# A change to a kernel

A Trainium2 kernel in raw Bass. Each change is traced through the code before it is run; then its result is given, and at the end why.

## The inputs

From the reference program:

~~~python
D_MODEL = 1024
BATCH = 1
SEQ = 1024
DEPTH = 1
DEC_BATCH = 8
DEC_SEQ = 8
PAST_LEN = 1024
PAGE_SIZE = 128
D_CONV = D_MODEL // 2
CONV_WIDTH = 3
N_HEADS = 8
HEAD_DIM = 64
D_ATT = N_HEADS * HEAD_DIM
D_FF = 4 * D_MODEL
Q_BLOCK = 128
RMS_EPS = 1e-6
SB_BIAS_INIT = -8.0
SPLIT_POINTS = (D_CONV, 2 * D_CONV, 3 * D_CONV,
                3 * D_CONV + D_ATT, 3 * D_CONV + 2 * D_ATT, 3 * D_CONV + 3 * D_ATT,
                3 * D_CONV + 3 * D_ATT + D_MODEL)
D_IN = 3 * D_CONV + 3 * D_ATT + 2 * D_MODEL
kernel_name = "hybrid_shortconv_stickbreaking_step"
_drawn_inputs = setup_inputs
def setup_inputs(seed: int = 0) -> dict:
    key = jax.random.key(seed)
    ks = jax.random.split(key, 20)
    n_pages = PAST_LEN // PAGE_SIZE
    n_used = DEC_BATCH * n_pages
    n_pool = n_used + n_used // 4
    f32 = jnp.float32
    x_prompt = jax.random.normal(ks[0], (BATCH, SEQ, D_MODEL), f32)
    x_sample = jax.random.normal(ks[1], (DEC_BATCH, DEC_SEQ, D_MODEL), f32)
    cache_k = jax.random.normal(ks[2], (DEPTH, n_pool, PAGE_SIZE, N_HEADS, HEAD_DIM), f32)
    cache_v = jax.random.normal(ks[3], (DEPTH, n_pool, PAGE_SIZE, N_HEADS, HEAD_DIM), f32)
    state_conv = jax.random.normal(ks[4], (DEPTH, DEC_BATCH, CONV_WIDTH - 1, D_CONV), f32)
    page_table = jax.random.permutation(ks[5], n_pool)[:n_used].astype(jnp.int32).reshape(DEC_BATCH, n_pages)
    norm1_w = 1.0 + 0.02 * jax.random.normal(ks[6], (DEPTH, D_MODEL), f32)
    w_in = jax.random.normal(ks[7], (DEPTH, D_MODEL, D_IN), f32) * D_MODEL ** -0.5
    conv_w = jax.random.normal(ks[8], (DEPTH, CONV_WIDTH, D_CONV), f32) * CONV_WIDTH ** -0.5
    w_proj_conv = jax.random.normal(ks[9], (DEPTH, D_CONV, D_MODEL), f32) * D_CONV ** -0.5
    w_proj_attn = jax.random.normal(ks[10], (DEPTH, D_ATT, D_MODEL), f32) * D_ATT ** -0.5
    att_bias = SB_BIAS_INIT + 0.1 * jax.random.normal(ks[16], (DEPTH, N_HEADS), f32)
    w_out = jax.random.normal(ks[11], (DEPTH, D_MODEL, D_MODEL), f32) * D_MODEL ** -0.5
    norm2_w = 1.0 + 0.02 * jax.random.normal(ks[12], (DEPTH, D_MODEL), f32)
    w_up = jax.random.normal(ks[13], (DEPTH, D_MODEL, D_FF), f32) * D_MODEL ** -0.5
    w_down = jax.random.normal(ks[14], (DEPTH, D_FF, D_MODEL), f32) * D_FF ** -0.5
    norm_f_w = 1.0 + 0.02 * jax.random.normal(ks[15], (D_MODEL,), f32)
    return {"x_prompt": x_prompt, "x_sample": x_sample, "cache_k": cache_k, "cache_v": cache_v,
            "state_conv": state_conv, "page_table": page_table, "norm1_w": norm1_w, "w_in": w_in,
            "conv_w": conv_w, "w_proj_conv": w_proj_conv, "w_proj_attn": w_proj_attn,
            "att_bias": att_bias, "w_out": w_out,
            "norm2_w": norm2_w, "w_up": w_up, "w_down": w_down, "norm_f_w": norm_f_w}
def setup_inputs(seed=0):
    import zlib
    import numpy as np
    out = dict(_drawn_inputs(seed))
    spreads = {}
    factors = {'cache_k': 5.94,
     'cache_v': 4.694,
     'w_proj_attn': 4.687,
     'att_bias': 8.0,
     'norm2_w': 3.39,
     'norm_f_w': 2.846}
    for name, (base, spread) in spreads.items():
        noise = np.random.default_rng([zlib.crc32(name.encode()), seed]).standard_normal(out[name].shape)
        drawn = base * np.exp(spread * noise) if base else spread * noise
        out[name] = __import__('jax').numpy.asarray(drawn.astype(out[name].dtype))
    for name, factor in factors.items():
        out[name] = (out[name] * factor).astype(out[name].dtype)
    return out
~~~

## The kernel

This version passes the check below. Parts that the changes do not touch are left out, as marked.

~~~python
from contextlib import ExitStack
import collections
import concourse.bass as bass
from concourse import mybir
F32 = mybir.dt.float32
F32R = mybir.dt.float32r
I32 = mybir.dt.int32
ALU = mybir.AluOpType
ACT = mybir.ActivationFunctionType
P = 128
EPS = 1e-6
Z_MAX = 40.0
MASKED = -1e30
Q, K, V, C, U, B = range(6)
GRAN = 4
N_CONST = 2
N_COLS_IN = 6
N_EARLY, N_STEPS = 5, 78
CONV_STEPS = 7
def ds(start, size):
    return bass.ds(start, size)
def hybrid_layer(nc, x_prompt, x_sample, cache_k, cache_v, state_conv, page_table, norm1_w, w_in, conv_w,
                 w_proj_conv, w_proj_attn, att_bias, w_out, norm2_w, w_up, w_down, norm_f_w,
                 y_prompt, y_sample, k_prompt, v_prompt, conv_prompt, k_sample, v_sample, conv_sample):
    _, SEQ, D = x_prompt.shape
    NSEQ, NEW, _ = x_sample.shape
    _, N_POOL, PAGE, NH, HD = cache_k.shape
    N_PAGES = page_table.shape[1]
    DC = state_conv.shape[3]
    D_FF = w_up.shape[2]
    SMP = NSEQ * NEW
    NTOK = SEQ + SMP
    KT = D // P
    NB = SEQ // P
    NPAIR = NH * HD // P
    PAST = N_PAGES * PAGE
    KEYS = PAST + SMP
    NQ = D_FF // D
    NITER = NSEQ // 2
    assert PAGE == P and 2 * HD == P and DC == NPAIR * P and NB == 8 and PAST == 8 * P and 2 * NEW * NSEQ == P
    CH = [(0, 364), (364, 728), (728, NTOK)]
    COL = {Q: 3 * DC, K: 3 * DC + D // 2, V: 3 * DC + D, C: DC, U: 2 * DC, B: 0}
    COL_GC, COL_GA = 3 * DC + 3 * NH * HD, 3 * DC + 3 * NH * HD + D
# ... lines 44 to 54 left out
    def rows(w):
        return w.rearrange("o (k p) n -> p (o k) n", p=P)
    win, wpc, wpa, wo, wup, wdn = map(rows, (w_in, w_proj_conv, w_proj_attn, w_out, w_up, w_down))
    ctx = ExitStack()
    with ctx:
        cursor = [(nc.sbuf_base + 31) // 32 * 32]
        def place(name, shape, dt, at=None):
            size = 4
            for n in shape[1:]:
                size *= n
            off = cursor[0] if at is None else at
            if at is None:
                cursor[0] += (size + 31) // 32 * 32
            return nc.alloc_sbuf_tensor_at(name, shape, dt, offset=off)
# ... lines 69 to 75 left out
        N_OLD = 2 * NSEQ
        N_END = 2 + 2 * NSEQ
        AT_CW = NPAIR * N_OLD
        AT_W2 = AT_CW + 3 * NPAIR
        N_COL = AT_W2 + KT
        cols = place("cols", [P, N_COL - AT_CW], F32)
# ... lines 82 to 89 left out
        WIDE = KT * NTOK
# ... lines 91 to 97 left out
        br = place("br", [P, WIDE], F32)
# ... lines 99 to 105 left out
        CW = 364
# ... lines 107 to 109 left out
        CWB = -(-4 * CW // 32) * 32
        XIN = r4 + 4 * NTOK + CWB
# ... lines 112 to 115 left out
        END = max(XIN + 4 * (NB + 1) * P, r4 + 4 * CWB + 4 * NTOK, r4 + 8 * NTOK)
        assert END <= nc.sbuf_usable_end
        gb = [place(f"gb{s}", [P, NTOK], F32, r3 + s * 4 * NTOK) for s in range(KT)]
        gates = nc.dram_tensor("gates", [2 * KT, P, NTOK], F32, kind="Internal").ap()
        NY = 3
# ... lines 121 to 128 left out
        NV = 2 + SEQ + NSEQ * (2 + NEW)
        NZ, NT = 4, 2
        kh = place("kh", [P, NTOK], F32R)
        vcu = place("vcu", [P, NV], F32)
# ... lines 133 to 146 left out
        TILE = 4 * NEW
# ... lines 148 to 159 left out
        def f32(t):
            return t.bitcast(F32)
        def blocks(t, n=P):
            return t.rearrange("p (k n) -> p k n", n=n)
        ps = ctx.enter_context(nc.psum_tensor("ps", [P, 8 * 512], F32))
        X_BANK = [2 + 2 * (b % 3) for b in range(NB + 1)]
        def bank(b, a=0, e=512):
            return ps[:, b * 512 + a:b * 512 + e]
        ZB, TURN, AVB = 3, 5, 7
        SUM = (2, 7)
        credits = []
        def sem(name, credit=0):
            s = ctx.enter_context(nc.semaphore(name))
            if credit:
                credits.append((s, credit))
            return s
# ... lines 176 to 201 left out
        cols_in, cols_turned, cols_made = sem("cols_in"), sem("cols_turned"), sem("cols_made")
        pad_made, conv_step = sem("pad_made"), sem("conv_step")
        ends_made, ends_turned, end_rows_made, ends_out = (sem(n) for n in ("ends_made", "ends_turned", "end_rows_made", "ends_out"))
        page_in = [sem(f"page_in{s}") for s in range(4)]
# ... lines 206 to 230 left out
        f_turned, f_squared, f_root, f_rec, y_made = (sem(n) for n in ("f_turned", "f_squared", "f_root", "f_rec", "y_made"))
        y_out = [sem(f"y_out{s}") for s in range(NY)]
        UNITS = 2 * NB
        UNIT = [(h, t) for top in range(NB - 1, 0, -2) for h in range(2) for t in (top, top - 1)]
        def width(u):
            return (UNIT[u][1] + 1) * P
        def groups(u):
            n = width(u) // P
            return [(a, min(a + GRAN, n)) for a in range(0, n, GRAN)]
        def has(u):
            return 0 <= u < UNITS
        def is_pair_end(u):
            return has(u) and u % 2 == 1
        order = []
        def unit_slot(i, n, fill):
            if has(n + 1):
                order.append(("logits", i, n + 1))
            if has(n):
                order.append(("softplus", i, n))
            if has(n - 1):
                order.append(("suffix", i, n - 1))
            if has(n - 3):
                order.extend(("low", i, n - 3, j) for j in range(len(groups(n - 3))))
            if has(n + 1):
                order.append(("cap", i, n + 1))
            if has(n - 1):
                order.append(("weights", i, n - 1))
            if is_pair_end(n - 4):
                order.append(("out", i, n - 4))
            fill()
            if is_pair_end(n - 3):
                order.extend(("av", i, n - 3, j) for j in range(len(groups(n - 3))))
            if has(n - 2):
                order.extend(("turn", i, n - 2, j) for j in range(len(groups(n - 2))))
        FIRST, LAST = 2, UNITS + 3
        TAIL = UNITS - 1
        N_LATE = 8
        AHEAD = 0.95
        def work(n):
            return 4 * P + sum(width(u) for u in (n + 1, n - 1, n - 2, n - 3) if has(u))
        def nothing():
            pass
        def head_pair(i):
            dense = iter([(k, c) for k in range(6) for c in range(3)])
            late, taps = [], []
            upto = TAIL - 1
            total = sum(work(n) for n in range(FIRST, upto + 1))
            def dense_step():
                order.append(("dense", i, *next(dense)))
            def dense_halves(n):
                if taps:
                    order.append(taps.pop(0))
                seen = sum(work(m) for m in range(FIRST, n + 1))
                while n >= FIRST and len(late) < 2 * N_LATE and seen * 2 * N_LATE >= (len(late) + 1) * total * AHEAD:
                    half = len(late) % 2
                    chunk = next(dense) if half == 0 else late[-1][2:]
                    late.append((("first_half", "second_half")[half], i, *chunk))
                    if late[-1][0] == "first_half" and chunk == (B, 1):
                        order.extend(taps)
                        taps.clear()
                    order.append(late[-1])
                    if late[-1][0] == "first_half" and chunk == (B, 0):
                        taps.extend(("conv", i, w) for w in range(3))
            for n in range(5):
                dense_step()
                if i:
                    unit_slot(i - 1, TAIL + n, nothing)
            dense_step()
            dense_step()
            order.append(("k_out", i, 0))
            unit_slot(i, -1, nothing)
            dense_step()
            order.extend([("k_out", i, 1), ("k_out", i, 2)])
            unit_slot(i, 0, nothing)
            dense_step()
            order.append(("v_out", i, 0))
            unit_slot(i, 1, nothing)
            dense_step()
            order.extend([("v_out", i, 1), ("v_out", i, 2)])
            for n in range(FIRST, upto + 1):
                unit_slot(i, n, lambda: dense_halves(n))
            assert next(dense, None) is None and not taps
        N_GATE = 2 * 3 * 2 * KT
        gate_half = iter([("gate", t, c, half) for t in range(2 * KT) for c in range(3) for half in range(2)])
        def gate_chunk():
            order.append(next(gate_half))
            order.append(next(gate_half))
        for i in range(NPAIR):
            head_pair(i)
        for n in range(TAIL, LAST + 1):
            gate_chunk()
            unit_slot(NPAIR - 1, n, nothing)
        order.append(("p1_end",))
        order.extend(("load", "k", 0, g) for g in range(GRAN))
        BEGIN = 2 * (LAST + 1 - TAIL) + 3
        starts = [BEGIN, BEGIN + 10, BEGIN + 27, BEGIN + 44]
        chain = [starts[1], starts[2], starts[3], starts[3] + 17]
        beside = collections.defaultdict(list)
        for j in range(NITER):
            for t in range(4 * GRAN):
                h = starts[j] + (t // 2 if j == 0 else t)
                beside[h].append(("page", j, t))
# ... lines 333 to 337 left out
        for j in range(NITER):
# ... lines 339 to 341 left out
            at = chain[j]
            beside[at].extend([("s_new", j), ("s_cap", j)])
            beside[at + 1].append(("s_softplus", j))
            beside[at + 2].append(("s_suffix", j))
# ... lines 346 to 358 left out
        for h in range(2 * (LAST + 1 - TAIL), N_GATE):
            order.append(next(gate_half))
            order.extend(beside.pop(h, ()))
        assert not beside
        S_TURNS = [e for e in order if e[0] in ("page", "s_turn_w", "s_new", "s_out")]
        s_no = {e: n for n, e in enumerate(S_TURNS)}
        TURNS = [e for e in order if e[0] in ("k_out", "v_out", "turn")]
        turn_no = {e: n for n, e in enumerate(TURNS)}
        W_TURNS = [e for e in order if e[0] == "turn"]
        w_no = {e: n for n, e in enumerate(W_TURNS)}
        AVS = [e for e in order if e[0] == "av"]
        av_no = {e: n for n, e in enumerate(AVS)}
        assert UNITS % NZ == 0
        def both_turned(u, j):
            return av_no[("av", u[0], u[1] | 1, j)]
        N_DENSE = 18
        P1_DENSE = NPAIR * N_DENSE
        def chunk_read(eng, i, k, c):
            if k in (V, C):
                eng.wait_ge(dense_copied, i * 6 + 3 * (k - V) + c + 1)
            else:
                eng.wait_ge(dense_free, i * 12 + 3 * (k if k < V else k - 2) + c + 1 + 3)
        def bank_free(eng, i, k, c):
            if k == Q:
                eng.wait_ge(dense_free, i * 12 + c + 1)
            else:
                chunk_read(eng, i, k - 1, c)
        def by_dve(t):
            return t % 2 == 1
        def kct_copied(eng, j, t):
            if by_dve(t):
                eng.wait_ge(kct_dve, j * (2 * GRAN) + (t + 1) // 2)
            else:
                eng.wait_ge(kct_act, j * (2 * GRAN) + t // 2 + 1)
        def kct_free(eng, j, t):
            group = j * GRAN + t // GRAN
            if group >= 2:
                eng.wait_ge(logits_done, group - 1)
        def key_use(j):
            return 0 if j == 0 else 2 * j - 1
        def value_use(j):
            return 2 * NITER - 1 if j == NITER - 1 else 2 * j + 2
        def gate_no(e):
            return 3 * e[1] + e[2]
        def apart(eng):
            eng.sem_inc(passed, 1)
        def p1_over(eng):
            eng.wait_ge(o_made, NPAIR * NB)
            eng.wait_ge(dense_free, 12 * NPAIR + 3)
            eng.wait_ge(turned_used, len(AVS))
            for s in range(2):
                eng.wait_ge(stage_out[s], 48 * NPAIR + 1)
        block = ctx.enter_context(nc.Block())
        @block.sync
        def _(sp_):
            def weight_tile(slot, views, wait):
                sp_.wait_ge(w_split, wait)
                apart(sp_)
                dst = blocks(raw[slot])
                for half, view in enumerate(views):
                    sp_.dma_start(dst[:, half * 4:half * 4 + 4, :], view).then_inc(raw_in[slot], 16)
            def halves(w, k0, col):
                return [w[:, k0 + 4 * s:k0 + 4 * s + 4, ds(col, P)] for s in range(2)]
            sp_.dma_start(w1b[:, :], norm1_w.to_broadcast([P, D])).then_inc(w1_in, 16)
            for b in range(0, NB, 2):
                sp_.dma_start(blocks(xr, D)[:, b:b + 2, :], xp[:, b:b + 2, :]).then_inc(x_in[b // 2], 16)
            sp_.dma_start(xr[0:SMP, NB * D:(NB + 1) * D], xs).then_inc(x_in[NB // 2], 16)
            def store_rows(i, tile, j):
                s = (3 * (tile == V) + j) % 2
                sp_.wait_ge(stage_made, i * 6 + 3 * (tile == V) + j + 1)
                apart(sp_)
                prompt, sample = kv_out[tile]
                if j < 2:
                    sp_.dma_start(prompt[:, j * GRAN:(j + 1) * GRAN, ds(i * P, P)], blocks(stage[s])).then_inc(stage_out[s], 16)
                else:
                    sp_.dma_start(sample[:, ds(i * P, P)], stage[s][0:SMP, 0:P]).then_inc(stage_out[s], 16)
            def in_tile(n):
                if n < 6 * NPAIR:
                    i, k = n // 6, n % 6
                    weight_tile(n % 2, halves(win, 0, i * P + COL[k]), n + 1)
                elif n < 6 * NPAIR + 2 * KT:
                    f, k = divmod(n - 6 * NPAIR, 2)
                    weight_tile(n % 2, halves(win, 0, f * P + (COL_GC, COL_GA)[k]), n + 1)
                else:
                    f = n - 6 * NPAIR - 2 * KT
                    weight_tile(n % 2, [wpc[:, 0:4, ds(f * P, P)], wpa[:, 0:4, ds(f * P, P)]], n + 1)
            def page_group(j, g, src, use):
                numbers = [sp_.value_load(pages[0:1, ds(j * (2 * N_PAGES) + g * GRAN + n, 1)]) for n in range(GRAN)]
                for n, page in enumerate(numbers):
                    sp_.dma_start(cache[g][:, n * NPAIR * P:(n + 1) * NPAIR * P].rearrange("p (o n) -> p o n", o=1),
                                  src[ds(page, 1), :, :].rearrange("o p n -> p o n")).then_inc(page_in[g], 16)
            def gate_store(t):
                sp_.wait_ge(gate_free, 3 * t + 3)
                apart(sp_)
                sp_.dma_start(gates[t], gst[t % 2][:, :]).then_inc(gate_out[t % 2], 16)
            in_tile(Q)
            in_tile(K)
            for e in order:
                if e[0] in ("dense", "first_half") and e[3] == 0:
                    in_tile(e[1] * 6 + e[2] + 2)
                elif e[0] == "k_out":
                    store_rows(e[1], K, e[2])
                elif e[0] == "v_out":
                    store_rows(e[1], V, e[2])
                elif e[0] == "gate":
# ... lines 464 to 541 left out
            def step(ins):
                steps[0] += 1
                ins.then_inc(const_step, 1)
                pool.wait_ge(const_step, steps[0])
# ... lines 546 to 553 left out
            def split(t2, s, used):
                pool.wait_ge(raw_in[s], t2 * 32 + 32)
                if used is not None:
                    pool.wait_ge(*used)
                apart(pool)
                g.tensor_copy(wh[s][:, :], raw[s][:, :]).then_inc(w_hi, 1)
                return s
            def split_lo(s, t):
                pool.wait_ge(w_hi, t + 1)
                apart(pool)
                g.tensor_tensor(wl[s][:, :], raw[s][:, :], f32(wh[s][:, :]), ALU.subtract).then_inc(w_split, 1)
# ... lines 565 to 567 left out
            def cap_of(n):
                return ones[:, n * NEW:(n + 1) * NEW]
# ... lines 570 to 591 left out
            def in_tile(n, used):
                split(n // 2, n % 2, used)
                split_lo(n % 2, n)
# ... lines 595 to 609 left out
        def _(pe):
            mm, tr = nc.tensor.matmul, nc.tensor.transpose
            def product(out, w, lo_w, ks, mov_h, mov_l, cols, first=True, last=True):
                n = len(ks)
                for a, k in enumerate(ks):
                    x = slice(k * NTOK + cols[0], k * NTOK + cols[1])
                    for m, (lhs, rhs) in enumerate(((w, mov_h), (w, mov_l), (lo_w, mov_h))):
                        ins = mm(out, lhs[:, k * P:(k + 1) * P], rhs[:, x], start=(first and a == 0 and m == 0),
                                 stop=(last and a == n - 1 and m == 2))
                return ins
            def width_of(c):
                return CH[c][1] - CH[c][0]
# ... lines 622 to 635 left out
            def turn_bank(e):
                n = turn_no[e]
                if n >= 2:
                    was = TURNS[n - 2]
                    if was[0] == "turn":
                        pe.wait_ge(tl_made, w_no[was] + 1)
                    else:
                        pe.wait_ge(stage_made, was[1] * 6 + 3 * (was[0] == "v_out") + was[2] + 1)
                return TURN + n % 2
            def s_turn_bank(e):
# ... lines 646 to 657 left out
            def own_queries(n, p):
                return qblk[:, (n * NPAIR + p) * TILE:(n * NPAIR + p + 1) * TILE]
# ... lines 660 to 834 left out
            base = 6 * NPAIR + 3 * KT + 2
            def plain_tile(slot, tile_no, first_step, mov_h, mov_l, ready=None):
                pe.wait_ge(w_split, tile_no)
                for c in range(3):
                    pe.wait_ge(step_free, first_step + c + 1)
                    if ready is not None:
                        pe.wait_ge(ready[0], ready[1] + c)
                    product(bank(3 * slot + c, 0, width_of(c)), wh[slot], wl[slot], range(KT), mov_h, mov_l, CH[c]).then_inc(step_done, 1)
# ... lines 843 to 845 left out
                def turn_x(g):
                    n = 3 * f + g
                    pe.wait_ge(xt_free, n + 1)
                    for b in range(GRAN * g, min(GRAN * g + GRAN, NB + 1)):
                        m = P if b < NB else SMP
                        ins = tr(bank(6 + n % 2, (b % GRAN) * P, (b % GRAN) * P + m), xin[0:m, b * P:(b + 1) * P], ident[0:m, 0:m])
                    ins.then_inc(xt_turned, 1)
# ... lines 853 to 894 left out
        def _(act):
            A = nc.scalar.activation
# ... lines 897 to 904 left out
            def root(b):
                n, r = (P if b < NB else SMP), stat[b]
                act.wait_ge(x_in[b // 2], 16)
                if b == 0:
                    act.wait_ge(const_step, N_EARLY)
                else:
                    act.wait_ge(x_squared, b)
                A(sq0[0:n, :], xr[0:n, b * D:(b + 1) * D], ACT.Square, accum_out=r[0:n, 0:1]).then_inc(x_squared, 1)
                act.wait_ge(x_squared, b + 1)
                A(r[0:n, 1:2], r[0:n, 0:1], ACT.Sqrt, scale=1.0 / D, bias=eps[0:n, 0:1]).then_inc(x_root, 1)
            root(0)
            root(1)
            act.wait_ge(cols_turned, 1)
            A(ends[:, 0:AT_CW], bank(0, 0, AT_CW), ACT.Copy).then_inc(cols_made, 1)
            A(cols[:, :], bank(0, AT_CW, N_COL), ACT.Copy).then_inc(cols_made, 1)
            for b in range(NB + 1):
                if b + 2 <= NB:
                    root(b + 2)
                n, at = (P if b < NB else SMP), X_BANK[b] * 512
                act.wait_ge(x_turned, b + 1)
                A(blocks(xh, NTOK)[:, :, b * P:b * P + n], blocks(ps[:, at:at + D])[:, :, 0:n], ACT.Copy).then_inc(xh_done, 1)
            act.wait_ge(xl_done, NB + 1)
            act.wait_ge(consts_in, 16 * N_CONST)
            def evac(i, d):
                k, (a, z) = d // 3, CH[d % 3]
                if k == Q:
                    z = min(z, SEQ)
                if k in (Q, K):
                    act.wait_ge(dense_done, i * N_DENSE + d + 1)
                    A((qh, kh)[k][:, a:z], bank(d % 3, 0, z - a), ACT.Copy, scale=HD ** -0.5 if k == Q else 1.0).then_inc(evac_hi, 1)
                elif k == V:
                    if d % 3 == 0:
                        act.wait_ge(dense_free, i * 12 + 3)
                    act.wait_ge(dense_done, i * N_DENSE + d + 1)
                    A(vcu[:, a:z], bank(d % 3, 0, z - a), ACT.Copy).then_inc(dense_copied, 1)
                elif k == C:
                    act.wait_ge(dense_done, i * N_DENSE + d + 1)
                    apart(act)
                    A(br[:, ds(i * NTOK + a, z - a)], bank(d % 3, 0, z - a), ACT.Copy).then_inc(dense_copied, 1)
            def gate_evac(d):
                t, (a, z) = d // 3, CH[d % 3]
                if d % 3 == 0 and t >= 2:
                    act.wait_ge(gate_out[t % 2], 16 * (t // 2))
                act.wait_ge(gate_done, d + 1)
                A(gst[t % 2][:, a:z], bank(d % 2, 0, z - a), ACT.Copy).then_inc(gate_free, 1)
            act.preload_act_table_set("natural_log_exp_and_others")
            for e in order:
                if e[0] in ("dense", "first_half"):
                    d = e[1] * N_DENSE + 3 * e[2] + e[3]
                    if d > 0:
                        evac((d - 1) // N_DENSE, (d - 1) % N_DENSE)
                elif e[0] == "gate":
                    d = gate_no(e)
                    if e[3] == 0:
                        if d == 0:
                            evac(NPAIR - 1, N_DENSE - 1)
                        else:
                            gate_evac(d - 1)
                elif e[0] in ("k_out", "v_out"):
                    i = e[1]
                    m = 3 * (e[0] == "v_out") + e[2]
                    s = m % 2
                    act.wait_ge(turn_full, turn_no[e] + 1)
                    act.wait_ge(stage_out[s], i * 48 + 16 * (m // 2) + 1)
                    if m >= 5:
                        act.wait_ge(v_made, i * 3 + m - 4)
                    n, w = (P, 512) if e[2] < 2 else (SMP, P)
                    tb = (TURN + turn_no[e] % 2) * 512
                    A(stage[s][0:n, 0:w], ps[0:n, tb:tb + w], ACT.Copy).then_inc(stage_made, 1)
                elif e[0] == "softplus":
                    _, i, u = e
                    act.wait_ge(zc_ready, i * UNITS + u + 1)
                    A(sp[u % 2][:, 0:width(u)], zc[u % NZ][:, 0:width(u)], ACT.Exp).then_inc(exp_done, 1)
                    act.wait_ge(exp_done, i * UNITS + u + 1)
                    A(sp[u % 2][:, 0:width(u)], sp[u % 2][:, 0:width(u)], ACT.Ln, bias=1.0).then_inc(sp_made, 1)
                elif e[0] == "weights":
                    _, i, u = e
                    act.wait_ge(arg_made, i * UNITS + u + 1)
                    A(zc[u % NZ][:, 0:width(u)], zc[u % NZ][:, 0:width(u)], ACT.Exp).then_inc(w_made, 1)
                elif e[0] == "turn":
                    _, i, u, j = e
                    a, z = groups(u)[j]
                    n = both_turned((i, u), j)
                    x = UNIT[u][1] % 2 * P
                    act.wait_ge(turn_full, turn_no[e] + 1)
                    if u % 2 == 0 and n >= NT:
                        act.wait_ge(turned_used, n - NT + 1)
                    A(blocks(th[n % NT], 2 * P)[:, 0:z - a, x:x + P], blocks(bank(TURN + turn_no[e] % 2, 0, (z - a) * P)),
                      ACT.Copy).then_inc(th_made, 1)
                elif e[0] == "out":
                    _, i, u = e
# ... lines 996 to 999 left out
                    r, o = slice(h * HD, h * HD + HD), slice(HD - h * HD, 2 * HD - h * HD)
                    A(otmp[r, :], ps[o, AVB * 512:AVB * 512 + 2 * P], ACT.Copy).then_inc(otmp_made, 1)
                elif e[0] == "p1_end":
                    p1_over(act)
                    act.wait_ge(ends_turned, 1)
                    A(end_rows[:, :], ps[0:NPAIR * N_END, 2 * 512:2 * 512 + P], ACT.Copy).then_inc(end_rows_made, 1)
                    act.wait_ge(end_rows_made, 1)
                    for i in range(NPAIR):
# ... lines 1008 to 1010 left out
                elif e[0] == "page":
                    _, j, t = e
                    if not by_dve(t):
                        kct_free(act, j, t)
                        act.wait_ge(s_turned, s_no[e] + 1)
                        A(blocks(kct[t // GRAN % 2][:, :], 512)[:, :, t % GRAN * P:(t % GRAN + 1) * P],
                          blocks(bank(TURN + s_no[e] % 2)), ACT.Copy).then_inc(kct_act, 1)
                elif e[0] == "s_softplus":
                    j = e[1]
# ... lines 1020 to 1027 left out
                elif e[0] == "s_turn_w":
# ... lines 1029 to 1031 left out
                    act.wait_ge(s_turned, s_no[e] + 1)
                    A(swT[0:n, t * 512:t * 512 + w], ps[0:n, tb:tb + w], ACT.Copy).then_inc(swt_made, 1)
                elif e[0] == "s_new_sum":
                    _, j, n = e
                    act.wait_ge(so_full, j * 2 + n + 1)
                    A(so[n][:, :], ps[:, SUM[n] * 512:SUM[n] * 512 + P], ACT.Copy).then_inc(so_copied, 1)
            gate_evac(6 * KT - 1)
            act.wait_ge(so_made, 2 * NITER)
            act.wait_ge(ends_out, 16 * 2 * NPAIR)
            for k in range(KT):
                A(bh[:, k * NTOK:(k + 1) * NTOK], br[:, k * NTOK:(k + 1) * NTOK], ACT.Copy).then_inc(b_hi, 1)
            def sigmoids(f):
                for k in range(2):
                    b = (2 * f + k) % KT
                    act.wait_ge(gate_in[b], 16 * (2 * f // KT + 1))
                    A(gb[b][:, :], gb[b][:, :], ACT.Sigmoid).then_inc(sig_made, 1)
            sigmoids(0)
            for f in range(KT):
                for c in range(3):
# ... lines 1051 to 1053 left out
                    act.wait_ge(m_made, 3 * f + c + 1)
                    A(mh[:, f * NTOK + a:f * NTOK + z], gb[2 * f % KT][:, a:z], ACT.Copy).then_inc(m_hi, 1)
            with act.Fori(0, KT // 2) as j:
                for h in range(2):
                    f = j * 2 + h
                    for g in range(3):
# ... lines 1060 to 1062 left out
                        apart(act)
                        A(x1[:, ds(f * NTOK + g * 512, w)], bank(6 + n % 2, 0, w), ACT.Copy).then_inc(xt_free, 1)
                    for c in range(3):
                        n, (a, z) = 3 * h + c, CH[c]
                        act.wait_ge(step_free, j * 6 + n + 1 + 6)
                        apart(act)
                        A(yh[:, ds(f * NTOK + a, z - a)], x1[:, ds(f * NTOK + a, z - a)], ACT.Copy, scale=w2c[:, ds(f, 1)]).then_inc(y_hi, 1)
                        act.wait_ge(ssq_made, j * 6 + n + 1)
                        apart(act)
                        A(sqt[:, 0:z - a], x1[:, ds(f * NTOK + a, z - a)], ACT.Square).then_inc(sq_made, 1)
            for c in range(3):
                a, z = CH[c]
                act.wait_ge(rms_sum, c + 1)
                if c == 0:
                    act.wait_ge(xt_turned, 3 * KT)
                A(rms[:, a:z], bank(6 + c % 2, 0, z - a), ACT.Sqrt, scale=1.0 / D, bias=eps[:, 0:1]).then_inc(rms_root, 1)
            with act.Fori(0, NQ) as g:
                with act.Fori(0, KT // 2) as j:
                    for n in range(6):
# ... lines 1082 to 1086 left out
                        apart(act)
                        A(hh[:, ds((j * 2 + n // 3) * NTOK + a, z - a)], ts_[s][:, 0:z - a], ACT.Copy).then_inc(h_hi, 1)
            act.preload_act_table_set("sqrt_and_others")
            for b in range(NB + 1):
# ... lines 1091 to 1095 left out
                act.wait_ge(f_squared, b + 1)
                A(r[0:n, 1:2], r[0:n, 0:1], ACT.Sqrt, scale=1.0 / D, bias=eps[0:n, 0:1]).then_inc(f_root, 1)
        @block.vector
        def _(v):
            V_ = nc.vector
            v.wait_ge(const_step, N_EARLY)
            V_.tensor_copy(identr[:, :], ident[:, :]).then_inc(identr_made, 1)
            def scale_rows(b):
                n, r = (P if b < NB else SMP), stat[b]
                v.wait_ge(x_root, b + 1)
                V_.reciprocal(r[0:n, 2:3], r[0:n, 1:2]).then_inc(x_rec, 1)
                v.wait_ge(x_rec, b + 1)
                V_.scalar_tensor_tensor(out=xr[0:n, b * D:(b + 1) * D], in0=xr[0:n, b * D:(b + 1) * D], scalar=r[0:n, 2:3],
                                        in1=w1b[0:n, :], op0=ALU.mult, op1=ALU.mult).then_inc(x_scaled, 1)
            v.wait_ge(w1_in, 16)
            scale_rows(0)
            for b in range(NB + 1):
                if b < NB:
                    scale_rows(b + 1)
                n, at = (P if b < NB else SMP), X_BANK[b] * 512
                v.wait_ge(xh_done, b + 1)
                V_.tensor_tensor(blocks(xl, NTOK)[:, :, b * P:b * P + n], blocks(ps[:, at:at + D])[:, :, 0:n],
                                 f32(blocks(xh, NTOK)[:, :, b * P:b * P + n]), ALU.subtract).then_inc(xl_done, 1)
            v.wait_ge(consts_in, 16 * N_CONST)
            v.wait_ge(cols_made, 2)
            SB = 2 + SEQ
            def evac(i, d):
                k, c = d // 3, d % 3
                a, z = CH[c]
                src = bank(c, 0, z - a)
                if k in (V, C):
                    return
                v.wait_ge(dense_done, i * N_DENSE + d + 1)
                at = i * NTOK
                if k == Q:
                    e = min(z, SEQ)
                    v.wait_ge(evac_hi, i * 6 + d + 1)
                    if c == 2:
                        V_.tensor_scalar(qs[:, ds(i * SMP, SMP)], bank(c, e - a, z - a), HD ** -0.5, None, ALU.mult).then_inc(qs_made, 1)
                    V_.scalar_tensor_tensor(out=ql[:, a:e], in0=bank(c, 0, e - a), scalar=HD ** -0.5, in1=f32(qh[:, a:e]),
                                            op0=ALU.mult, op1=ALU.subtract).then_inc(dense_free, 1)
                elif k == K:
                    v.wait_ge(evac_hi, i * 6 + d + 1)
                    if c == 2:
                        V_.tensor_copy(ks[:, ds(i * SMP, SMP)], bank(c, SEQ - a, z - a)).then_inc(ks_made, 1)
                    V_.tensor_tensor(kl[:, a:z], src, f32(kh[:, a:z]), ALU.subtract).then_inc(dense_free, 1)
                elif k == U:
                    if c == 0:
                        v.wait_ge(turn_full, turn_no[("v_out", i, 2)] + 1)
                        V_.memset(vcu[:, 0:2], 0.0).then_inc(pad_made, 1)
                        V_.tensor_copy(vcu[:, SB:NV].rearrange("p (b x) -> p b x", x=2 + NEW)[:, :, 0:2],
                                       ends[:, ds(i * N_OLD, N_OLD)].rearrange("p (b w) -> p b w", w=2)).then_inc(pad_made, 1)
                    e = min(z, SEQ)
                    chunk_read(v, i, C, c)
                    ins = V_.tensor_tensor(vcu[:, 2 + a:2 + e], ps[:, c * 512:c * 512 + e - a], br[:, ds(at + a, e - a)], ALU.mult)
                    if c == 2:
                        ins.then_inc(conv_step, 1)
                        x = c * 512 + e - a
                        ins = V_.tensor_tensor(vcu[:, SB:NV].rearrange("p (b x) -> p b x", x=2 + NEW)[:, :, 2:2 + NEW],
                                               ps[:, x:x + SMP].rearrange("p (b t) -> p b t", t=NEW),
                                               br[:, ds(at + SEQ, SMP)].rearrange("p (b t) -> p b t", t=NEW), ALU.mult)
                    ins.then_inc(dense_free, 1)
                elif k == B:
                    if c == 0:
                        v.wait_ge(conv_step, i * CONV_STEPS + CONV_STEPS)
                    V_.tensor_tensor(br[:, ds(at + a, z - a)], src, br[:, ds(at + a, z - a)], ALU.mult).then_inc(dense_free, 1)
            def conv(i, w):
                if w == 0:
                    chunk_read(v, i, U, 2)
                    v.wait_ge(pad_made, i * 2 + 2)
                    v.wait_ge(conv_step, i * CONV_STEPS + 1)
                    V_.tensor_copy(ends[:, ds(i * 2 + AT_CW, 2)], vcu[:, SEQ:SEQ + 2]).then_inc(ends_made, 1)
                    V_.tensor_copy(ends[:, ds(i * N_OLD, N_OLD)].rearrange("p (b w) -> p b w", w=2),
                                   vcu[:, SB:NV].rearrange("p (b x) -> p b x", x=2 + NEW)[:, :, NEW:NEW + 2]).then_inc(ends_made, 1)
                wc = cols[:, ds(i + w * NPAIR, 1)]
                outs = (br[:, ds(i * NTOK, SEQ)], br[:, ds(i * NTOK + SEQ, SMP)].rearrange("p (b t) -> p b t", t=NEW))
                ins_ = (vcu[:, w:w + SEQ], vcu[:, SB:NV].rearrange("p (b x) -> p b x", x=2 + NEW)[:, :, w:w + NEW])
                for q in range(2):
                    if w == 0:
                        op = V_.tensor_scalar(outs[q], ins_[q], wc, None, ALU.mult)
                    else:
                        v.wait_ge(conv_step, i * CONV_STEPS + 1 + 2 * (w - 1) + q + 1)
                        op = V_.scalar_tensor_tensor(out=outs[q], in0=ins_[q], scalar=wc, in1=outs[q], op0=ALU.mult, op1=ALU.add)
                    op.then_inc(conv_step, 1)
            def own_q(j):
                for n in range(2):
                    for h in range(2):
                        r = slice(h * HD, h * HD + HD)
                        own = n * 2 * NEW + h * NEW
                        dst = qblk[r, n * NPAIR * TILE:(n + 1) * NPAIR * TILE].rearrange("p (w x) -> p w x", x=TILE)[:, :, own:own + NEW]
                        src = qs[r, :].rearrange("p (w x) -> p w x", x=SMP)[:, :, ds(j * (2 * NEW) + n * NEW, NEW)]
                        V_.tensor_copy(dst, src).then_inc(qblk_made, 1)
            for e in order:
                i = e[1] if len(e) > 1 else 0
                if e[0] in ("dense", "first_half"):
                    d = i * N_DENSE + 3 * e[2] + e[3]
                    if d > 0:
                        evac((d - 1) // N_DENSE, (d - 1) % N_DENSE)
                elif e[0] == "gate":
                    if gate_no(e) == 0 and e[3] == 0:
                        evac(NPAIR - 1, N_DENSE - 1)
                elif e[0] == "conv":
                    conv(i, e[2])
                elif e[0] == "cap":
                    u = e[2]
                    W, h = width(u), UNIT[u][0]
                    v.wait_ge(z_full, i * UNITS + u + 1)
                    bias = bias_p[:, ds(i * 2 + h, 1)]
                    if W > P:
                        V_.tensor_scalar(zc[u % NZ][:, 0:W - P], ps[:, ZB * 512:ZB * 512 + W - P], bias, Z_MAX, ALU.add, ALU.min)
                    V_.scalar_tensor_tensor(out=zc[u % NZ][:, W - P:W], in0=ps[:, ZB * 512 + W - P:ZB * 512 + W], scalar=bias,
                                            in1=diag_cap[:, :], op0=ALU.add, op1=ALU.min).then_inc(zc_ready, 1)
                elif e[0] == "suffix":
                    u = e[2]
                    W = width(u)
                    rev = sp[u % 2][:, 0:W][:, ::-1]
                    v.wait_ge(sp_made, i * UNITS + u + 1)
                    V_.tensor_tensor_scan(rev, rev, rev, 0.0, ALU.add, ALU.bypass).then_inc(suffix_made, 1)
                    v.wait_ge(suffix_made, i * UNITS + u + 1)
                    V_.tensor_tensor(zc[u % NZ][:, 0:W], zc[u % NZ][:, 0:W], sp[u % 2][:, 0:W], ALU.subtract).then_inc(arg_made, 1)
                elif e[0] == "low":
# ... lines 1217 to 1222 left out
                    V_.tensor_tensor(blocks(tl[s], 2 * P)[:, 0:z - a, x:x + P], blocks(bank(TURN + turn_no[turn] % 2, 0, (z - a) * P)),
                                     f32(blocks(th[s], 2 * P)[:, 0:z - a, x:x + P]), ALU.subtract).then_inc(tl_made, 1)
                elif e[0] == "v_out":
                    m = 3 + e[2]
                    s = m % 2
# ... lines 1228 to 1238 left out
                elif e[0] == "out":
# ... lines 1240 to 1242 left out
                    v.wait_ge(otmp_made, i * NB + u // 2 + 1)
                    V_.tensor_tensor(br[r, ds(i * NTOK + (4 * NTOK + t // 2 * (2 * P)), 2 * P)], ps[r, AVB * 512:AVB * 512 + 2 * P],
                                     otmp[r, :], ALU.add).then_inc(o_made, 1)
                elif e[0] == "p1_end":
                    p1_over(v)
# ... lines 1248 to 1260 left out
                elif e[0] == "s_cap":
# ... lines 1262 to 1264 left out
                    V_.scalar_tensor_tensor(out=zs_c[:, PAST:KEYS], in0=bank(TURN + s_no[new] % 2, 0, SMP), scalar=bias_s[:, 0:1],
                                            in1=new_cap[:, ds(j * SMP, SMP)], op0=ALU.add, op1=ALU.min).then_inc(new_z_read, 1)
                    V_.tensor_scalar(zs_c[:, 0:PAST], ps[:, ZB * 512:ZB * 512 + PAST], bias_s[:, 0:1], Z_MAX,
                                     ALU.add, ALU.min).then_inc(s_zc, 1)
                    if j + 1 < NITER:
                        own_q(j + 1)
                elif e[0] == "s_suffix":
                    j = e[1]
                    rev = sp_s[:, :][:, ::-1]
                    v.wait_ge(s_sp, j + 1)
                    V_.tensor_tensor_scan(rev, rev, rev, 0.0, ALU.add, ALU.bypass).then_inc(s_suffix, 1)
                    v.wait_ge(s_suffix, j + 1)
                    V_.tensor_tensor(zs_c[:, :], zs_c[:, :], sp_s[:, :], ALU.subtract).then_inc(s_arg, 1)
# ... lines 1278 to 1287 left out
            for k in range(KT):
                x = slice(k * NTOK, (k + 1) * NTOK)
                v.wait_ge(b_hi, k + 1)
                V_.tensor_tensor(bl[:, x], br[:, x], f32(bh[:, x]), ALU.subtract).then_inc(b_lo, 1)
            def m_low(d):
                f, (a, z) = d // 3, CH[d % 3]
                v.wait_ge(m_hi, d + 1)
                V_.tensor_tensor(ml[:, f * NTOK + a:f * NTOK + z], gb[2 * f % KT][:, a:z], f32(mh[:, f * NTOK + a:f * NTOK + z]),
                                 ALU.subtract).then_inc(m_lo, 1)
            for d in range(3 * KT):
# ... lines 1298 to 1300 left out
                v.wait_ge(proj_done, d + 1)
                V_.tensor_tensor(gc, bank(2 + 2 * (d % 2), 0, z - a), gc, ALU.mult).then_inc(gated_c, 1)
                V_.tensor_tensor(ga, bank(3 + 2 * (d % 2), 0, z - a), ga, ALU.mult).then_inc(gated_a, 1)
                if d:
                    m_low(d - 1)
                v.wait_ge(gated_c, d + 1)
                v.wait_ge(gated_a, d + 1)
                V_.tensor_tensor(gc, gc, ga, ALU.add).then_inc(m_made, 1)
            m_low(3 * KT - 1)
            V_.memset(ssq[:, :], 0.0).then_inc(ssq_made, 1)
            with v.Fori(0, KT // 2) as j:
                for h in range(2):
                    f = j * 2 + h
                    for c in range(3):
# ... lines 1315 to 1318 left out
                        v.wait_ge(step_done, j * 6 + n + 1)
                        V_.tensor_tensor(x, bank(n, 0, z - a), x, ALU.add).then_inc(step_free, 1)
                        v.wait_ge(step_free, j * 6 + n + 1 + 6)
                        v.wait_ge(y_hi, j * 6 + n + 1)
                        V_.scalar_tensor_tensor(out=yl[:, y], in0=x, scalar=w2c[:, ds(f, 1)], in1=f32(yh[:, y]),
                                                op0=ALU.mult, op1=ALU.subtract).then_inc(y_lo, 1)
                        v.wait_ge(sq_made, j * 6 + n + 1)
                        v.wait_ge(ssq_made, j * 6 + n + 1)
                        V_.tensor_tensor(ssq[:, a:z], ssq[:, a:z], sqt[:, 0:z - a], ALU.add).then_inc(ssq_made, 1)
            for c in range(3):
                a, z = CH[c]
# ... lines 1330 to 1332 left out
            with v.Fori(0, NQ) as g:
                with v.Fori(0, KT // 2) as j:
                    def low(n):
                        a, z = CH[n % 3]
                        y = ds((j * 2 + n // 3) * NTOK + a, z - a)
                        v.wait_ge(h_hi, g * (3 * KT) + j * 6 + n + 1)
                        V_.tensor_tensor(hl[:, y], ts_[n % 2][:, 0:z - a], f32(hh[:, y]), ALU.subtract).then_inc(h_lo, 1)
                    for n in range(6):
                        a, z = CH[n % 3]
                        v.wait_ge(step_done, g * (6 * KT) + j * 6 + 3 * KT + n + 1)
                        V_.scalar_tensor_tensor(out=tt[n % 2][:, 0:z - a], in0=bank(n, 0, z - a), scalar=0.0, in1=rms[:, a:z],
                                                op0=ALU.max, op1=ALU.mult).then_inc(step_free, 1)
                        if n >= 1:
                            low(n - 1)
                    low(5)
                with v.Fori(0, KT // 2) as j:
                    for n in range(6):
                        a, z = CH[n % 3]
                        x = x1[:, ds((j * 2 + n // 3) * NTOK + a, z - a)]
                        v.wait_ge(step_done, g * (6 * KT) + j * 6 + 6 * KT + n + 1)
                        V_.tensor_tensor(x, bank(n, 0, z - a), x, ALU.add).then_inc(step_free, 1)
            v.wait_ge(wf_in, 16)
            for b in range(NB + 1):
# ... lines 1356 to 1361 left out
                V_.scalar_tensor_tensor(out=yst[s][0:n, :], in0=ps[0:n, (b % 4) * 1024:(b % 4) * 1024 + D], scalar=r[0:n, 2:3],
                                        in1=wfb[0:n, :], op0=ALU.mult, op1=ALU.mult).then_inc(y_made, 1)
INPUTS = ["x_prompt", "x_sample", "cache_k", "cache_v", "state_conv", "page_table", "norm1_w", "w_in", "conv_w",
          "w_proj_conv", "w_proj_attn", "att_bias", "w_out", "norm2_w", "w_up", "w_down", "norm_f_w"]
def kernel(**inputs):
# ... lines 1367 to 1377 left out
    for name in INPUTS:
        a = np.ascontiguousarray(inputs[name])
        arrays["in_" + name] = a
        args.append(nc.dram_tensor("in_" + name, a.shape, mybir.dt.from_np(a.dtype), kind="ExternalInput").ap())
    for name, shape in shapes:
        args.append(nc.dram_tensor("out_" + name, shape, F32, kind="ExternalOutput").ap())
# ... lines 1384 to 1387 left out
~~~

## The check

Each version is built for the chip and then run in the instruction-level simulator with its race detector on. The run must end, and the outputs must be finite and agree with the reference within bounds. A version can fail by a data race, a semaphore race, a deadlock, NaN or inf, wrong values, a read of memory that it has not written, or a refusal by the build. The simulator fills memory that was never written with NaN and refuses most reads of bytes that still belong to an earlier tile.

## Change 1, to the kernel above

~~~diff
--- before.py
+++ after.py
@@ -249,10 +249,10 @@
                 order.append(("softplus", i, n))
             if has(n - 1):
                 order.append(("suffix", i, n - 1))
+            if has(n + 1):
+                order.append(("cap", i, n + 1))
             if has(n - 3):
                 order.extend(("low", i, n - 3, j) for j in range(len(groups(n - 3))))
-            if has(n + 1):
-                order.append(("cap", i, n + 1))
             if has(n - 1):
                 order.append(("weights", i, n - 1))
             if is_pair_end(n - 4):
@@ -285,12 +285,16 @@
                     half = len(late) % 2
                     chunk = next(dense) if half == 0 else late[-1][2:]
                     late.append((("first_half", "second_half")[half], i, *chunk))
-                    if late[-1][0] == "first_half" and chunk == (B, 1):
+                    if late[-1][0] == "second_half" and chunk == (B, 1):
                         order.extend(taps)
                         taps.clear()
                     order.append(late[-1])
-                    if late[-1][0] == "first_half" and chunk == (B, 0):
+                    if late[-1][0] == "second_half" and chunk == (B, 0):
                         taps.extend(("conv", i, w) for w in range(3))
+            def late_work(n):
+                dense_halves(n)
+                if n == FIRST:
+                    order.append(("v_out", i, 2))
             for n in range(5):
                 dense_step()
                 if i:
@@ -303,12 +307,12 @@
             order.extend([("k_out", i, 1), ("k_out", i, 2)])
             unit_slot(i, 0, nothing)
             dense_step()
+            unit_slot(i, 1, nothing)
             order.append(("v_out", i, 0))
-            unit_slot(i, 1, nothing)
             dense_step()
-            order.extend([("v_out", i, 1), ("v_out", i, 2)])
+            order.append(("v_out", i, 1))
             for n in range(FIRST, upto + 1):
-                unit_slot(i, n, lambda: dense_halves(n))
+                unit_slot(i, n, lambda: late_work(n))
             assert next(dense, None) is None and not taps
         N_GATE = 2 * 3 * 2 * KT
         gate_half = iter([("gate", t, c, half) for t in range(2 * KT) for c in range(3) for half in range(2)])
@@ -402,6 +406,11 @@
             return 3 * e[1] + e[2]
         def apart(eng):
             eng.sem_inc(passed, 1)
+        SB = 2 + SEQ
+        def taps(i, w):
+            return (cols[:, ds(i + w * NPAIR, 1)],
+                    (br[:, ds(i * NTOK, SEQ)], br[:, ds(i * NTOK + SEQ, SMP)].rearrange("p (b t) -> p b t", t=NEW)),
+                    (vcu[:, w:w + SEQ], vcu[:, SB:NV].rearrange("p (b x) -> p b x", x=2 + NEW)[:, :, w:w + NEW]))
         def p1_over(eng):
             eng.wait_ge(o_made, NPAIR * NB)
             eng.wait_ge(dense_free, 12 * NPAIR + 3)
@@ -971,6 +980,13 @@
                     n, w = (P, 512) if e[2] < 2 else (SMP, P)
                     tb = (TURN + turn_no[e] % 2) * 512
                     A(stage[s][0:n, 0:w], ps[0:n, tb:tb + w], ACT.Copy).then_inc(stage_made, 1)
+                elif e[0] == "conv" and e[2] == 0:
+                    i = e[1]
+                    wc, outs, ins_ = taps(i, 0)
+                    chunk_read(act, i, U, 2)
+                    act.wait_ge(pad_made, i * 2 + 2)
+                    for q in range(2):
+                        A(outs[q], ins_[q], ACT.Copy, scale=wc).then_inc(conv_step, 1)
                 elif e[0] == "softplus":
                     _, i, u = e
                     act.wait_ge(zc_ready, i * UNITS + u + 1)
@@ -1118,7 +1134,6 @@
                                  f32(blocks(xh, NTOK)[:, :, b * P:b * P + n]), ALU.subtract).then_inc(xl_done, 1)
             v.wait_ge(consts_in, 16 * N_CONST)
             v.wait_ge(cols_made, 2)
-            SB = 2 + SEQ
             def evac(i, d):
                 k, c = d // 3, d % 3
                 a, z = CH[c]
@@ -1167,16 +1182,12 @@
                     V_.tensor_copy(ends[:, ds(i * 2 + AT_CW, 2)], vcu[:, SEQ:SEQ + 2]).then_inc(ends_made, 1)
                     V_.tensor_copy(ends[:, ds(i * N_OLD, N_OLD)].rearrange("p (b w) -> p b w", w=2),
                                    vcu[:, SB:NV].rearrange("p (b x) -> p b x", x=2 + NEW)[:, :, NEW:NEW + 2]).then_inc(ends_made, 1)
-                wc = cols[:, ds(i + w * NPAIR, 1)]
-                outs = (br[:, ds(i * NTOK, SEQ)], br[:, ds(i * NTOK + SEQ, SMP)].rearrange("p (b t) -> p b t", t=NEW))
-                ins_ = (vcu[:, w:w + SEQ], vcu[:, SB:NV].rearrange("p (b x) -> p b x", x=2 + NEW)[:, :, w:w + NEW])
-                for q in range(2):
-                    if w == 0:
-                        op = V_.tensor_scalar(outs[q], ins_[q], wc, None, ALU.mult)
-                    else:
+                else:
+                    wc, outs, ins_ = taps(i, w)
+                    for q in range(2):
                         v.wait_ge(conv_step, i * CONV_STEPS + 1 + 2 * (w - 1) + q + 1)
-                        op = V_.scalar_tensor_tensor(out=outs[q], in0=ins_[q], scalar=wc, in1=outs[q], op0=ALU.mult, op1=ALU.add)
-                    op.then_inc(conv_step, 1)
+                        V_.scalar_tensor_tensor(out=outs[q], in0=ins_[q], scalar=wc, in1=outs[q], op0=ALU.mult,
+                                                op1=ALU.add).then_inc(conv_step, 1)
             def own_q(j):
                 for n in range(2):
                     for h in range(2):
@@ -1187,7 +1198,7 @@
                         V_.tensor_copy(dst, src).then_inc(qblk_made, 1)
             for e in order:
                 i = e[1] if len(e) > 1 else 0
-                if e[0] in ("dense", "first_half"):
+                if e[0] in ("dense", "second_half"):
                     d = i * N_DENSE + 3 * e[2] + e[3]
                     if d > 0:
                         evac((d - 1) // N_DENSE, (d - 1) % N_DENSE)
~~~

### Trace

1. Hunks in order.
 - `unit_slot`: `cap` of unit n+1 now precedes `low` of unit n-3 (`zc`, turn banks 5/6, `tl`).
 - `dense_halves`: taps are queued after `second_half` of (B,0) and flushed before `second_half` of (B,1). `late_work` emits `("v_out", i, 2)` at n = FIRST.
 - `head_pair`: `v_out` 0 follows `unit_slot(i, 1)`. `v_out` 2 leaves the early part.
 - New `SB` and `taps(i, w)` over `cols`, `br`, `vcu`.
 - ScalarE performs tap 0 and increments `conv_step` twice.
 - VectorE loses tap 0 and keeps the `ends` copies and taps 1 and 2.
 - VectorE evacuates at `dense`/`second_half` instead of `dense`/`first_half`.

2. `cap` before `low`. Does `cap(n+1)` overwrite `zc[(n+1)%4]`, the slot of unit n-3, while TensorE still transposes it? Formerly `low(n-3)`, which consumes those transposes, stood in front. `cap` waits only `z_full >= i*UNITS+u+1`. In the order list `turn(n-3)` ends slot n-1 and `logits(n+1)` opens slot n. The Trainium skill's tensor engine page states that matmuls start and complete in program order, so `z_full` for n+1 is raised after the transposes of n-3. Example: `cap` 4 in slot 3 follows `turn` 0 of slot 2. The slot is free by `z_full`.

3. Does the swap upset `sp`? `softplus(n+1)` writes `sp[(n+1)%2]`, which `suffix(n-1)` reads, on the strength of `zc_ready`. `cap(n+1)` still follows `suffix(n-1)` on VectorE, so that order survives. A cycle would need `logits(n+1)` to wait for `low(n-3)`. `turn_bank` waits on `TURNS[n - 2]`, and with at most two groups a unit that is an earlier unit's `low` or a staged row. No cycle arises.

4. Late halves by hand. `total` is 37888, times 0.95 and over 16 gives 2249.6 work per half. Cumulative work is 3328, 7552, 11520, 15488, 18944, 22144, 25088, 28032, 30464, 32640, 34560, 36480. The half counts for n = 2..13 are 1, 3, 5, 6, 8, 9, 11, 12, 13, 14, 15, 16. Ten dense steps come first, so the halves are C1, C2, U0, U1, U2, B0, B1, B2. B0's second half falls in slot 9. Slot 10 pops tap 0, then emits B1's first half. Slot 11 pops tap 1, flushes tap 2, then emits B1's second half. `taps` is empty at the assert.

5. `v_out` 2 lands in slot 2 after C1's first half and before `turn(0, j)`. The sequence of `TURNS` and its bank parity are therefore the old ones. V2 is evacuated by ScalarE at dense C0, before `v_out` 1. `v_out` 0 needs columns 0..511, so V0 and V1; V1 is evacuated at dense V2, before it. VectorE's U0 evacuation waits `turn_full` of `v_out` 2 and now runs at U1's second half, half 8 in slot 6. No hang. Staging: m = 5 waits `stage_out[1]` at i*48+33 and `v_made`, both from earlier entries. First `av` use is slot 4, after `v_out` 1.

6. VectorE evacuation at `second_half`. Does TensorE stall on a bank? B0's first half needs U0's `dense_free`, given at U1's second half; B1 needs U1, given at U2's second half; B2 needs U2, given at B0's second half. Each precedes in the list. B0's evacuation is at B1's second half, after the flush; B1's is at B2's; B2's is at the next pair's dense Q0 or gate 0. Next-pair Q2 needs B2, so it too is met. Every d from 0 to 17 is evacuated once, in order.

7. ScalarE tap 0: inputs. `chunk_read(act, i, U, 2)` waits `dense_free >= i*12+12`; with the offset of 3 that is U's third chunk. The prompt product of chunk 2 increments only `conv_step`, which ScalarE does not wait for. Is that product finished? The sample product behind it carries `dense_free`; the vector page says the next op does not start until the pipe empties, and the PSUM page calls the queue strict FIFO, so its increment follows the earlier write. `pad_made` covers the two pad writes. `cols` was written by ScalarE; VectorE waited `cols_made >= 2` before any `dense_free` of this pair, so the read is ordered through it. Outputs overwrite C in `br`, whose readers are those same U products.

8. Operands of tap 0: SBUF fp32 input and output, a `[P, 1]` pointer scale, and an (8, 8) strided pattern for the samples. The ScalarE page gives per-partition scale pointers for ACTIVATE, and `Copy` does not depend on a special table set. Columns `i + 0 * NPAIR` are tap 0's weights. The local list `taps` in `head_pair` only shadows the function there.

9. `conv_step` now has two incrementing engines. Values within a pair: U gives 1; ScalarE gives 2 and 3; VectorE gives 4 to 7. Suspicion: VectorE tap 1 q=0 waits for 2, and its own increment could make 3 before ScalarE's q=1 does, letting q=1 pass early. The two `conv_step` waits alone do not exclude that. Between tap 0 (slot 10) and tap 1 (slot 11) stands `out` of unit 7 in slot 11, before the fill. VectorE there executes `v.wait_ge(otmp_made, i * NB + u // 2 + 1)`, an increment ScalarE issues after both tap-0 activations. ScalarE is strict FIFO, so by tap 1 both activations have finished and the value is already 3. The wait for 3 is unambiguous.

10. The remaining waits: VectorE's value 1 in tap 0 comes from U itself, since ScalarE's increments follow `dense_free` of the later U product. B0 waits for 7, which includes ScalarE's two. Next-pair V writes to `vcu` wait `dense_free >= i*12+3`, meaning the previous pair's B evacuations, hence all tap reads and `ends` copies. Tap 0 touches no PSUM.

11. No failure follows from the printed lines. Some TensorE and VectorE lines are left out, among them the `v_out` and `low` bodies, so those rest on their printed partners. The riskiest new access is VectorE tap 1 on `br`'s sample part, written by ScalarE; the `otmp_made` wait of `out` 7 closes it. The forecast is a pass.

Verdict before the run: it passes the check (chance of passing: 84 in 100).

### Result

The version passed the check. It also gave the right result on a Trainium2 chip.

## Why change 1 passed

A near version deadlocked:

~~~text
DeadlockException: Deadlock detected!
simulate(): machine quiescent with 29 timeline(s) still parked — deadlock:
  core 0 I-11369: parked on SemWait { wait: SyncWait { sync_type: semaphore, id: 123, ant_name: Some("dense_free"), wait_mode: sem_ge_imm, wait_value: Some(12), wait_reg: None }, receive_overhead_ns: 11 }
  core 0 I-1925: parked on SemWait { wait: SyncWait { sync_type: semaphore, id: 122, ant_name: Some("dense_done"), wait_mode: sem_ge_reg, wait_value: None, wait_reg: Some("Pool_tmp_1909") }, receive_overhead_ns: 8 }
[cut]
~~~

From that version to this one:

~~~diff
--- before.py
+++ after.py
@@ -286,9 +286,9 @@
                     chunk = next(dense) if half == 0 else late[-1][2:]
                     late.append((("first_half", "second_half")[half], i, *chunk))
-                    if late[-1][0] == "first_half" and chunk == (B, 1):
+                    if late[-1][0] == "second_half" and chunk == (B, 1):
                         order.extend(taps)
                         taps.clear()
                     order.append(late[-1])
-                    if late[-1][0] == "first_half" and chunk == (B, 0):
+                    if late[-1][0] == "second_half" and chunk == (B, 0):
                         taps.extend(("conv", i, w) for w in range(3))
             def late_work(n):
~~~

The easy place to break is the wait in front of tap 0. Both engines run `chunk_read(..., i, U, 2)`, which for i = 0 is `dense_free` >= 12. The twelfth count is U2's evacuation, and VectorE alone makes it. The change moves that evacuation to `if e[0] in ("dense", "second_half"):`, so U2 is evacuated when VectorE reaches B0's second half.

The passing version queues the taps only after that entry, by `late[-1][0] == "second_half" and chunk == (B, 0)`. B0's halves fall in slots 8 and 9, and tap 0 is popped in slot 10, so U2's evacuation comes first.

The near version keyed the queueing on `"first_half"`. `taps` was then filled in slot 8, and slot 9 popped tap 0 before B0's second half. VectorE waits for 12 ahead of its own increment in its own in-order queue. The message agrees: `dense_free`, `wait_value: Some(12)`. The parked engine is not named; it is likely VectorE or ScalarE, which wait for the same count. The `dense_done` wait is likely downstream.

Before the change the evacuation ran at `first_half` too, so tap 0 after B0's first half was safe. The rule comes from the code; strict FIFO comes from the PSUM page.

The trace in hindsight. The forecast was right. Step 4 places B0's second half in slot 9 and tap 0 in slot 10, and step 6 gives U2's `dense_free` "at B0's second half". Together they close the deadlock, though no step joins them to VectorE's own wait in tap 0. Its cumulative work, half counts and `conv_step` values recount correctly.

Step 7 is false where it cites "the next op does not start until the pipe empties" as the order of the two U products: the same vector page says that a next op that is not held starts earlier, and that DRAIN is not a data-visibility fence. In-order completion on the queue has to carry that point.

The left-out `low` and `v_out` bodies were not shown; the pass shows no fault there in the simulator or in that chip run.

To carry over. When an engine's evacuation is moved to a later entry of a shared order list, check that every entry of that same engine which waits for its increment still comes after it, including entries popped from a side list such as `taps`.
